# A change to a kernel

A Trainium2 kernel in raw Bass. Each change is traced through the code before it is run; then its result is given, and at the end why.

## The inputs

From the reference program:

~~~python
D_MODEL = 1024
BATCH = 1
SEQ = 512
DEPTH = 2
GRID_W = 64
CTX_LEN = 256
ROPE_BASE = 10000.0
ALPHA = (2 * DEPTH) ** 0.25
BETA = (8 * DEPTH) ** -0.25
N_EVEN = (DEPTH + 1) // 2
N_ODD = DEPTH // 2
Q_BLOCK = 128
EPS = 1e-5
NEG = -1e30
H_MLA = 8
MLA_NOPE = 64
MLA_ROPE = 32
MLA_V = 64
MLA_Q_LORA = 384
MLA_KV_LORA = 256
H_RET = 4
RET_DK = 128
RET_DV = 128
RET_CHUNK = 128
AB_IN = MLA_Q_LORA + MLA_KV_LORA + MLA_ROPE + 2 * H_RET * RET_DK + 2 * H_RET * RET_DV
AB_MIX = H_MLA * MLA_V + H_RET * RET_DV
H_M = 8
M_DK = 64
M_DV = 128
M_CHUNK = 64
CONV_W = 3
M_IN = 2 * H_M * M_DK + 2 * H_M * M_DV + 4 * H_M
M_MIX = H_M * M_DV
D_FF = -(-8 * D_MODEL // (3 * 256)) * 256
kernel_name = 'hybrid_mla_retention_mlstm_dit'
_drawn_inputs = setup_inputs
def setup_inputs(seed: int = 0) -> dict:
    key = jax.random.key(seed)
    ks = jax.random.split(key, 24)
    f32 = jnp.float32
    D = D_MODEL
    def nrm(k, shape, s):
        return s * jax.random.normal(k, shape, f32)
    ret_base = jnp.log1p(-(2.0 ** (-5.0 - jnp.arange(H_RET, dtype=f32))))
    f_lin = jnp.linspace(3.0, 6.0, H_M, dtype=f32)
    zeros_h = jnp.zeros((H_M,), f32)
    gate_base = jnp.stack([zeros_h, f_lin, zeros_h, f_lin])
    return {
        'x': nrm(ks[0], (BATCH, SEQ, D), 1.0),
        'c': nrm(ks[1], (BATCH, D), 1.0),
        'ctx': nrm(ks[2], (BATCH, CTX_LEN, D), 1.0),
        'c_ctx': nrm(ks[3], (D,), 1.0),
        'mod_w': nrm(ks[4], (DEPTH, D, 6 * D), 0.5 * D ** -0.5),
        'mod_b': nrm(ks[5], (DEPTH, 6 * D), 0.02),
        'ln_g': 1.0 + nrm(ks[6], (DEPTH, 2, D), 0.02),
        'ln_b': nrm(ks[7], (DEPTH, 2, D), 0.02),
        'ffn_w_in': nrm(ks[8], (DEPTH, D, 2 * D_FF), D ** -0.5),
        'ffn_w_out': nrm(ks[9], (DEPTH, D_FF, D), BETA * D_FF ** -0.5),
        'ab_w_in': nrm(ks[10], (N_EVEN, D, AB_IN), D ** -0.5),
        'mla_q_norm': 1.0 + nrm(ks[11], (N_EVEN, MLA_Q_LORA), 0.02),
        'mla_w_uq': nrm(ks[12], (N_EVEN, MLA_Q_LORA, H_MLA * (MLA_NOPE + MLA_ROPE)), MLA_Q_LORA ** -0.5),
        'mla_kv_norm': 1.0 + nrm(ks[13], (N_EVEN, MLA_KV_LORA), 0.02),
        'mla_w_ukv': nrm(ks[14], (N_EVEN, MLA_KV_LORA, H_MLA * (MLA_NOPE + MLA_V)), MLA_KV_LORA ** -0.5),
        'ret_log_decay': ret_base * (1.0 + nrm(ks[15], (N_EVEN, 2, H_RET), 0.05)),
        'ab_w_out': nrm(ks[16], (N_EVEN, AB_MIX, D), BETA * AB_MIX ** -0.5),
        'm_w_in': nrm(ks[17], (N_ODD, D, M_IN), D ** -0.5),
        'm_conv_w': nrm(ks[18], (N_ODD, CONV_W, 2 * H_M * M_DK), CONV_W ** -0.5),
        'm_conv_b': nrm(ks[19], (N_ODD, 2 * H_M * M_DK), 0.02),
        'm_gate_b': gate_base[None] + nrm(ks[20], (N_ODD, 4, H_M), 0.1),
        'm_norm_g': 1.0 + nrm(ks[21], (N_ODD, M_MIX), 0.02),
        'm_w_out': nrm(ks[22], (N_ODD, M_MIX, D), BETA * M_MIX ** -0.5),
    }
def setup_inputs(seed=0):
    import zlib
    import numpy as np
    out = dict(_drawn_inputs(seed))
    spreads = {}
    factors = {'ctx': 3.534,
     'c_ctx': 2.898,
     'mod_b': 4.931,
     'mla_q_norm': 8.0,
     'mla_w_uq': 8.0,
     'mla_kv_norm': 8.0,
     'mla_w_ukv': 3.29,
     'ret_log_decay': 3.245,
     'm_conv_b': 8.0,
     'm_norm_g': 8.0}
    for name, (base, spread) in spreads.items():
        noise = np.random.default_rng([zlib.crc32(name.encode()), seed]).standard_normal(out[name].shape)
        drawn = base * np.exp(spread * noise) if base else spread * noise
        out[name] = __import__('jax').numpy.asarray(drawn.astype(out[name].dtype))
    for name, factor in factors.items():
        out[name] = (out[name] * factor).astype(out[name].dtype)
    return out
~~~

## The kernel

This version passes the check below. Parts that the changes do not touch are left out, as marked.

~~~python
from contextlib import ExitStack
import numpy as np
import concourse.bass as bass
from concourse import mybir
F32 = mybir.dt.float32
F32R = mybir.dt.float32r
ALU = mybir.AluOpType
ACT = mybir.ActivationFunctionType
AX = mybir.AxisListType
P = 128
D = 1024
KD = D // P
LAT, CTX = 512, 256
T = LAT + CTX
TT = T // P
LT = LAT // P
GRID_W = 64
ROPE_BASE = 10000.0
DEPTH = 2
ALPHA = (2 * DEPTH) ** 0.25
EPS = 1e-5
# ... lines 22 to 26 left out
H_M, M_DK, M_DV = 8, 64, 128
# ... lines 28 to 41 left out
V_C, V_CC, V_LG, V_LB = 0, 8, 16, 48
V_QN, V_KVN, V_CW, V_CB, V_NG = 80, 83, 85, 109, 117
# ... lines 44 to 47 left out
K_ID, K_ONE, K_RR, K_RM = 0, 128, 256, 384
# ... lines 49 to 87 left out
def build(nc, x, c, ctx, c_ctx, mod_w, mod_b, ln_g, ln_b, ffn_w_in, ffn_w_out, ab_w_in, mla_q_norm, mla_w_uq,
# ... lines 89 to 91 left out
    def sb(name, shape, dt=F32, at=None):
        return (at or es).enter_context(nc.sbuf_tensor(name, shape, dt))
# ... lines 94 to 98 left out
    def sem(name):
        return es.enter_context(nc.semaphore(name))
    kc = sb("kc", [P, K_BASE])
    ident, ones = kc[:, K_ID:K_ID + P], kc[:, K_ONE:K_ONE + P]
    rot_ret, rot_mla = kc[:, K_RR:K_RR + P], kc[:, K_RM:K_RM + P]
    selx = under(("selx", [P, KD, T], F32R))
    xT = sb("xT", [P, KD, T])
    ring = sb("ring", [P, RING, UNIT])
    vcol = sb("vcol", [P, P])
# ... lines 108 to 112 left out
    again = sb("again", [P, 64])
    epsc = sb("epsc", [P, 1])
# ... lines 115 to 119 left out
    lnm, lnr, s1, s2 = (lnbuf[:, i, :] for i in range(4))
# ... lines 121 to 123 left out
    ph = phase()
# ... lines 125 to 148 left out
    ph = phase()
# ... lines 150 to 165 left out
    ph = phase()
# ... lines 167 to 198 left out
    ph = phase()
# ... lines 200 to 211 left out
    ph = phase()
# ... lines 213 to 225 left out
    ph = phase()
# ... lines 227 to 236 left out
    ph.close()
    def w_part(s, part):
        return wsplit[:, (s + 2) % RING, part, :]
# ... lines 240 to 250 stand in the diff
              ("out1", N_OUT), ("ffn1", N_FFN))
    NB = {}
    UB = {}
# ... lines 254 to 273 left out
    ZB = (0, KD + 3 * KD)
# ... lines 275 to 286 left out
    landed = [sem(f"landed{i}") for i in range(RING)]
    consts_in, tabs_in, x_in, wq_in, wkv_in, gate_in = (sem(s) for s in ("consts_in", "tabs_in", "x_in", "wq_in", "wkv_in", "gate_in"))
    unit_done = sem("unit_done")
    vec_T, vec_ev, scol_ok, xT_mm, xT_ev = (sem(s) for s in ("vec_T", "vec_ev", "scol_ok", "xT_mm", "xT_ev"))
    mod_row, mod_T = sem("mod_row"), sem("mod_T")
    mod_ev = sem("mod_ev")
    input_full, input_hi, input_lo, xa_done, gains_ok = (sem(s) for s in ("input_full", "input_hi", "input_lo", "xa_done", "gains_ok"))
    ln_sub, ln_subp = sem("ln_sub"), sem("ln_subp")
    ip_ev, sq_made, rms_mm, rms_ln, rms_ready, cq_norm = (sem(s) for s in ("ip_ev", "sq_made", "rms_mm", "rms_ln", "rms_ready", "cq_norm"))
    rope_mm, rope_ev, rope_done, rg_ready = (sem(s) for s in ("rope_mm", "rope_ev", "rope_done", "rg_ready"))
    strip_in, strip_exp = sem("strip_in"), sem("strip_exp")
    ret_s, ret_p, ret_o, ret_ev, ret_var, ret_rstd = (sem(s) for s in ("ret_s", "ret_p", "ret_o", "ret_ev", "ret_var", "ret_rstd"))
    mp_mm, mp_ev, mrope_mm, mrope_ev, mrope_done, qr_cp = (sem(s) for s in ("mp_mm", "mp_ev", "mrope_mm", "mrope_ev", "mrope_done", "qr_cp"))
    att_s, att_nmx, att_exp, att_t, att_tA, att_tB, att_o, att_n = (sem(s) for s in ("att_s", "att_nmx", "att_exp", "att_t", "att_tA", "att_tB", "att_o", "att_n"))
    oT_mm, oT_hi, oT_ev, z_ev = sem("oT_mm"), sem("oT_hi"), sem("oT_ev"), sem("z_ev")
    ln_sq, ln_sum1, ln_sum2, ln_mm, ln_mean, ln_var, ln_rstd, ln_norm, x_new = (sem(s) for s in ("ln_sq", "ln_sum1", "ln_sum2", "ln_mm", "ln_mean", "ln_var", "ln_rstd", "ln_norm", "x_new"))
    z_hi, z_lo, z_cols, late_gate = (sem(s) for s in ("z_hi", "z_lo", "z_cols", "late_gate"))
    hi_made, lo_made, ffn_tile, silu_done, h_done, uhi_done, ulo_done = (sem(s) for s in ("hi_made", "lo_made", "ffn_tile", "silu_done", "h_done", "uhi_done", "ulo_done"))
    kr_hi, qk_hi, qk_lo, att_r, att_p = (sem(s) for s in ("kr_hi", "qk_hi", "qk_lo", "att_r", "att_p"))
    gate_w, gate_mm, gate_ev, f_ev, conv_done, silu_ev, vg_ev, pad_ok = (sem(s) for s in ("gate_w", "gate_mm", "gate_ev", "f_ev", "conv_done", "silu_ev", "vg_ev", "pad_ok"))
    ls_in, ls_ln, rows_ok, floor_in, floor_ok, tr_mm, tr_ev = (sem(s) for s in ("ls_in", "ls_ln", "rows_ok", "floor_in", "floor_ok", "tr_mm", "tr_ev"))
    row_zero, nx_hi, nx_lo, wr_in, wr_exp, qr_in, qx_hi, qx_lo, sel_ok = (sem(s) for s in ("row_zero", "nx_hi", "nx_lo", "wr_in", "wr_exp", "qr_in", "qx_hi", "qx_lo", "sel_ok"))
    m_kt, m_kw, m_mb, mexp, msel, m_qb, m_q, m_s, m_p, m_u, m_st = (sem(s) for s in ("m_kt", "m_kw", "m_mb", "mexp", "msel", "m_qb", "m_q", "m_s", "m_p", "m_u", "m_st"))
# ... lines 310 to 316 stand in the diff
    RET_TILES = [(j, 0) for j in range(TT)] + [(j, 1) for j in range(LT, TT)]
    ATT_LAG = 3
    def paT_at(j, seg):
        return (j * LAT, LAT) if seg == 0 else (TT * LAT + (j - LT) * CTX, CTX)
# ... lines 321 to 331 left out
    M_SCALE, R_SCALE, A_SCALE = M_DK ** -0.5, RET_D ** -0.5, DQ ** -0.5
# ... lines 333 to 355 left out
    NORM_ENDS = (2, 4, 6, 8)
# ... lines 357 to 359 left out
    def _(sp):
        def unit(n, dst, src):
            sp.dma_start(dst, src).then_inc(landed[n % RING], 16)
        def slot_free(n):
            if n >= RING:
                direct, i = freed_by[n - RING]
                sp.wait_ge(unit_done if direct else lo_made, i + 1)
# ... lines 367 to 374 left out
        for f, c0 in enumerate(F_COLS):
# ... lines 376 to 380 left out
            if f == RING:
                sp.wait_ge(xT_mm, KD)
                sp.dma_start(cosR[:, :, :], consts[:, K_COSR:K_COSR + 2 * LAT].rearrange("p (a t) -> p a t", a=2)).then_inc(tabs_in, 16)
                sp.dma_start(cosM[:, :, :], consts[:, K_COSM:K_COSM + 2 * LAT].rearrange("p (a t) -> p a t", a=2)).then_inc(tabs_in, 16)
                sp.dma_start(rel[:, :], consts[:, K_REL:K_REL + REL_W]).then_inc(tabs_in, 16)
                sp.dma_start(lgc[:, 0, :], ret_log_decay[0].rearrange("a h -> (a h)").partition_broadcast(P)).then_inc(tabs_in, 16)
                w_q = mla_w_uq[0].rearrange("(k p) (h d) -> k p h d", p=P, h=H_MLA)
                for k in range(KQ):
                    for c0, a, b in ((Q_ROPE, NOPE, DQ), (Q_NOPE, 0, NOPE)):
                        dst = wuq[:, k, c0:c0 + H_MLA * (b - a)].rearrange("p (h d) -> p h d", h=H_MLA)
                        sp.dma_start(dst, w_q[k, :, :, a:b]).then_inc(wq_in, 16)
# ... lines 392 to 396 left out
        sp.wait_ge(unit_done, UB["in0"] + N_IN0)
        w_kv = mla_w_ukv[0].rearrange("(k p) (h d) -> k p h d", p=P, h=H_MLA)
        for k in range(KKV):
            for c0, a, b in ((KV_NOPE, 0, NOPE), (KV_V, NOPE, NOPE + MLA_V)):
                dst = wukv[:, k, c0:c0 + H_MLA * (b - a)].rearrange("p (h d) -> p h d", h=H_MLA)
                sp.dma_start(dst, w_kv[k, :, :, a:b]).then_inc(wkv_in, 16)
# ... lines 403 to 411 left out
        def ffn_units(l):
# ... lines 413 to 416 left out
            for third, (j0, nj) in enumerate(THIRDS):
                start = 0
                if third == 0:
# ... lines 420 to 425 left out
                with sp.Fori(start, nj // 2) as it:
                    for s in range(4):
                        sp.wait_ge(lo_made, it * 4 + (U + s - RING + 1))
# ... lines 429 to 431 left out
                with sp.Fori(0, 2) as it:
                    for s in range(4):
                        sp.wait_ge(lo_made, it * 4 + (U + s - RING + 1))
# ... lines 435 to 452 left out
        w_out = m_w_out[0].rearrange("(k p) n -> p k n", p=P)
        for m in range(KD):
            n = NB["out1"] + m
# ... lines 456 to 465 stand in the diff
        def loaded(n):
            pe.wait_ge(landed[n % RING], 16 * (n // RING + 1))
        pe.wait_ge(consts_in, 16 * 13)
        pe.transpose(half(0)[:, 0:96], brow[0:96, :], ident[0:96, 0:96])
        pe.transpose(half(1)[:, 0:V_ROWS], vrow[0:V_ROWS, :], ident[0:V_ROWS, 0:V_ROWS]).then_inc(vec_T, 1)
# ... lines 471 to 479 left out
        def mod_rows_stacked(l, g, bank, first=0, end=KD):
# ... lines 481 to 487 left out
        def mod_columns(l, g, pair):
            pe.wait_ge(mod_row, MOD_AT[l, g])
            for b in range(KD):
                mm = pe.transpose(pair[:, 2 * b:2 * b + 2], mrow[0:2, b * P:(b + 1) * P], ident[0:2, 0:2])
# ... lines 492 to 495 left out
        for k in range(KD):
# ... lines 497 to 499 left out
            for t in range(TT):
                mm = pe.transpose(PS[b][:, t * P:(t + 1) * P], xin[:, t, k * P:(k + 1) * P], ident)
# ... lines 502 to 573 left out
        def token_major(stage, i0, banks, wsp, h_hi, h_lo, ready):
            for q in range(4):
                i = i0 + q
                split_unit(stage, i)
                for k in (2 * q, 2 * q + 1):
                    w_hi, w_lo = (wsp[a][:, i % 2, 512 * (k % 2):512 * (k % 2) + 512] for a in range(2))
                    for t, b in banks:
                        if k == 0:
                            ready(b)
                        cols = slice(t * P, (t + 1) * P)
# ... lines 584 to 773 left out
        def ln_sums(i):
            l = i // 2
            for q, (src, ready, count) in enumerate(((s1, ln_sum1, i + 1), (s2, ln_sum2, KD * (i + 1)))):
                pe.wait_ge(ready, count)
                for a, b, _ in SEGS[l]:
                    mm = pe.matmul(ln_pairs(i)[q][:, a:b], ones, src[:, a:b], start=True, stop=True)
                mm.then_inc(ln_mm, 1)
        def ffn(l):
            U, J = FB[l], JB[l]
            z0 = ZB[l] + KD
            for third, (j0, nj) in enumerate(THIRDS):
# ... lines 785 to 792 left out
                if third == 0:
                    pe.wait_ge(z_cols, l + 1)
                    for s in range(4):
                        pe.wait_ge(lo_made, U + s + 1)
                        if s == 2:
                            pe.wait_ge(ln_mean, 2 * l + 1)
                        if s == 3:
                            pe.wait_ge(ln_var, 2 * l + 1)
# ... lines 801 to 824 left out
                with pe.Fori(0 if third else 2, nj // 2) as it:
                    for s in range(4):
                        if s % 2 == 0:
                            if third:
                                pe.wait_ge(z_ev, z0 + KD * third - 2 + s)
# ... lines 830 to 835 left out
                with pe.Fori(0, 2) as it:
                    for s in range(4):
                        if s < 2:
                            pe.wait_ge(h_done, J + nj - 1 + s + H_CREDIT)
                        pe.wait_ge(z_ev, it * 4 + (z0 + KD * third + s - 3))
# ... lines 841 to 900 left out
        for k in range(KD):
            split_unit("in1", 16 + k)
            for b in (4, 5, 6, 7, 0, 1, 2, 3):
                if k == 0:
                    pe.wait_ge(vg_ev, {2: 3, 3: 4, 0: 5, 1: 6}[b // 2])
                cols, c0 = slice((b // 2) * P, (b // 2 + 1) * P), 512 * (b % 2)
# ... lines 907 to 937 left out
        def m_scores(p):
            pe.wait_ge(mexp, 4 * p + 4)
            for c in range(LT):
                for b in range(2):
                    rows, cols = slice(M_DK * b, M_DK * (b + 1)), slice(c * P, (c + 1) * P)
# ... lines 943 to 957 left out
        def m_values(i):
# ... lines 959 to 965 left out
            cols = slice(c * P, (c + 1) * P)
# ... lines 967 to 969 left out
            for d in range(2):
                n = order_tile(d, c)
                for b in range(2):
                    rows = slice(M_DK * b, M_DK * (b + 1))
                    pe.matmul(dst(b, d), qs[rows, p % 2, d, cols], stt_[rows, p % 2, d, n, :], start=(d == 0), stop=False,
                              skip_group_check=True)
            for d in range(2):
                for b in range(2):
                    mm = pe.matmul(dst(b, d), pe_[:, p % 2, b, d, cols], mv[:, c, 2 * p + b, :], start=False, stop=True,
# ... lines 979 to 986 left out
        for p in range(1, NP + 1):
# ... lines 988 to 1002 left out
            if p == NP:
                for c in range(4):
                    if c % 2 == 0:
                        pe.wait_ge(mn_done, c // 2 + 1)
# ... lines 1007 to 1019 stand in the diff
        steps = 0
        def step(ins):
            nonlocal steps
            steps += 1
            ins.then_inc(act_step, 1)
            act.wait_ge(act_step, steps)
        rows = [(c[0], V_C, 8), (c_ctx, V_CC, 8), (ln_g.rearrange("l s n -> (l s n)"), V_LG, 32),
                (ln_b.rearrange("l s n -> (l s n)"), V_LB, 32), (mla_q_norm[0], V_QN, KQ), (mla_kv_norm[0], V_KVN, KKV),
                (m_conv_w[0].rearrange("w n -> (w n)"), V_CW, 24), (m_conv_b[0], V_CB, 8), (m_norm_g[0], V_NG, 8)]
        act.dma_start(kc[:, :], consts[:, 0:K_BASE]).then_inc(consts_in, 16)
        for src, at, nr in rows:
# ... lines 1031 to 1037 left out
        act.activation(scol[:, :], vcol[:, V_C:V_C + 16], ACT.Silu).then_inc(scol_ok, 1)
        def split_high(stage, i, w_hi, width=UNIT):
# ... lines 1040 to 1043 left out
            act.activation(w_hi[:, i % 2, :], ring[:, n % RING, :], ACT.Copy).then_inc(hi_made, 1)
        def next_input(i, hi, raw, scale, bias, ready, first, split=None):
            segs = ALL_SEGS if i < 3 else SEGS[1]
            split_after = {0: (0, 1), 2: (6, 7)}.get(i)
            for k in range(KD):
                act.wait_ge(ready, first + k + 1)
                for a, b, v in segs:
                    ins = act.activation(raw[:, k, a:b], xT[:, k, a:b], ACT.Identity, bias=bias(k, v), scale=scale(k, v))
                ins.then_inc(input_full, 1)
                act.wait_ge(input_full, KD * i + k + 1)
                act.activation(hi[:, k, 0:b], raw[:, k, 0:b], ACT.Copy).then_inc(input_hi, 1)
                if split_after is None:
                    split(k)
                elif k in split_after:
                    split(split_after.index(k))
# ... lines 1059 to 1062 left out
        def strips(h):
            b, lgf, lgb = h % 2, h, H_RET + h
            act.wait_ge(strip_in, 2 * h + 1)
            act.activation(strip[:, b, 0:REL_W], strip[:, b, 0:REL_W], ACT.Exp, scale=lgc[:, 0, lgf:lgf + 1])
            act.activation(strip[:, b, REL_W:], rel[:, 0:S2_W], ACT.Exp, scale=lgc[:, 0, lgf:lgf + 1], bias=lgc[:, 2, lgf:lgf + 1])
            act.activation(stripb, stripb, ACT.Exp, scale=lgc[:, 1, lgb:lgb + 1]).then_inc(strip_exp, 1)
        def strips_end(h):
            lgb = H_RET + h
            act.wait_ge(strip_in, 2 * h + 2)
            act.activation(stripb[:, 0:S2_W], rel[:, 0:S2_W], ACT.Exp, scale=lgc[:, 1, lgb:lgb + 1],
                           bias=lgc[:, 3, lgb:lgb + 1]).then_inc(strip_exp, 1)
        def inverse_rms(i, k):
            act.wait_ge(rms_mm, i + 1)
            act.activation(rms[:, i, :], PS[3][:, 0:T], ACT.Ln, scale=1.0 / (k * P), bias=epsc[:, :]).then_inc(rms_ln, 1)
            act.wait_ge(rms_ln, i + 1)
            act.activation(rms[:, i, :], rms[:, i, :], ACT.Exp, scale=-0.5).then_inc(rms_ready, 1)
        act.wait_ge(eps_ok, 1)
        for f in range(NF):
# ... lines 1081 to 1091 left out
            act.activation(dst, src, ACT.Copy).then_inc(ip_ev, 1)
# ... lines 1093 to 1101 left out
        for i in range(3):
            act.activation(rv[:, 2 * i:2 * i + 2, :], PS[i][:, :].rearrange("p (t d) -> p t d", t=2), ACT.Copy).then_inc(ip_ev, 1)
# ... lines 1104 to 1124 left out
        def att_high(h):
            ks_, qs_ = kss[h % 2], qss[h % 2]
            act.wait_ge(qr_cp, h + 1)
            if h < 2:
                act.activation(ks_[NOPE:DQ, 0, :], krope[NOPE:DQ, :], ACT.Copy).then_inc(kr_hi, 1)
# ... lines 1130 to 1132 left out
            act.activation(qs_[0:DQ, 0, :], qh[0:DQ, h, :], ACT.Copy).then_inc(qk_hi, 1)
        for m, (kind, i) in enumerate(MLA):
            if m == 3:
                act.wait_ge(ret_var, 1)
                step(act.activation(rrs[:, :], rmv[:, :, 1], ACT.Ln, bias=epsc[:, :]))
                act.activation(rrs[:, :], rrs[:, :], ACT.Exp, scale=-0.5).then_inc(ret_rstd, 1)
# ... lines 1139 to 1144 left out
            else:
                dst, scale = (qh, A_SCALE) if kind == "q_nope" else (kh, 1.0)
# ... lines 1147 to 1158 left out
        def att_copy(it):
# ... lines 1160 to 1164 left out
            act.activation(dst, PS[2][:, 0:LAT].rearrange("p (j q) -> p j q", q=P), ACT.Copy).then_inc(att_tA, 1)
# ... lines 1166 to 1172 left out
        def ln_square(i, m):
# ... lines 1174 to 1176 left out
            if KD * i + m >= 2:
                act.wait_ge(ln_sum2, KD * i + m - 1)
            act.activation(sq[:, m % 2, 0:NT[l]], xT[:, m, 0:NT[l]], ACT.Square).then_inc(ln_sq, 1)
        def layer_norm(i):
            l, nt = i // 2, NT[i // 2]
            act.activation(lnr[:, 0:1], epsc[:, :], ACT.Ln)
            act.wait_ge(ln_mm, 2 * i + 1)
            sums = ln_pairs(i)[0][:, 0:nt]
            act.activation(lnm[:, 0:nt], sums, ACT.Copy, scale=1.0 / D)
            act.activation(s1[:, 0:nt], sums, ACT.Square, scale=1.0 / D).then_inc(ln_mean, 1)
            act.wait_ge(ln_var, i + 1)
            step(act.activation(lnr[:, 0:nt], s2[:, 0:nt], ACT.Ln))
            act.activation(lnr[:, 0:nt], lnr[:, 0:nt], ACT.Exp, scale=-0.5).then_inc(ln_rstd, 1)
# ... lines 1190 to 1198 left out
        def ffn_split(l, u, s, width, n_of):
# ... lines 1200 to 1202 left out
            act.activation(w_part(s, 0)[:, 0:width], ring[:, (NB[f"ffn{l}"] + s) % RING, 0:width], ACT.Copy).then_inc(hi_made, 1)
# ... lines 1204 to 1232 left out
        def ffn(l):
# ... lines 1234 to 1238 left out
            def late_silu(j):
                act.wait_ge(late_gate, 2 * l + j + 1)
                for a, b, v in SEGS[l]:
                    ins = act.activation(sg[:, j, a:b], sg[:, j, a:b], ACT.Silu, bias=late_c[:, j, 1, 2 * v + 1:2 * v + 2])
                ins.then_inc(silu_done, 1)
            def late_u(j):
                act.wait_ge(h_done, JB[l] + j + 1 + H_CREDIT)
                act.activation(hidden(0, j)[0][:, 0:nt], hu[:, j, 0:nt], ACT.Copy).then_inc(uhi_done, 1)
# ... lines 1247 to 1257 left out
            for third, (j0, nj) in enumerate(THIRDS):
# ... lines 1259 to 1262 left out
                def high(it, jj):
# ... lines 1264 to 1266 left out
                    act.activation(dst, hu[:, jj, 0:nt], ACT.Copy).then_inc(uhi_done, 1)
                with act.Fori(0 if third else 1, nj // 2 - 1) as it:
# ... lines 1269 to 1282 left out
                for m in range(KD):
                    if m + 2 < KD:
                        split_static(V + m + 2, nj * P)
                    elif third < 2:
# ... lines 1287 to 1295 stand in the diff
        act.dma_start(wgr[:, :, :], m_w_in[0].rearrange("(k p) n -> p k n", p=P)[:, :, C_MG:C_MG + 4 * H_M]).then_inc(gate_in, 16)
        for g in range(4):
            act.dma_start(gb[32 * g:32 * g + H_M, :], m_gate_b[0, g].unsqueeze(1)).then_inc(gate_in, 16)
        act.dma_start(selr[0:NROW, :], consts[0:NROW, K_SEL:K_SEL + SEL_W]).then_inc(gate_in, 16)
# ... lines 1300 to 1303 left out
        for g, dst in enumerate((li, gt, li, gt)):
            act.activation(dst[0:H_M, g // 2, :], PS[3][32 * g:32 * g + H_M, 0:T], ACT.Identity,
                           bias=gb[32 * g:32 * g + H_M, :]).then_inc(gate_ev, 1)
        def conv_in(f):
# ... lines 1308 to 1314 left out
            ins = act.activation(cpad[:, f % 2, 1:1 + LAT], PS[f % 3][:, 0:LAT], ACT.Copy)
            if f >= 4:
                ins = act.activation(cpad[:, f % 2, LAT + 3:T + 3], PS[f % 3][:, LAT:T], ACT.Copy)
            ins.then_inc(f_ev, 1)
        def conv_out(f):
            act.wait_ge(conv_done, f + 1)
            bias = vcol[:, V_CB + f:V_CB + f + 1]
            if f < 4:
                act.activation(mq[:, f, :], cacc[:, f % 2, 0:LAT], ACT.Silu, bias=bias).then_inc(silu_ev, 1)
            else:
                act.activation(mk[:, f - 4, 0:LAT], cacc[:, f % 2, 0:LAT], ACT.Silu, bias=bias)
                act.activation(mk[:, f - 4, LAT:T], cacc[:, f % 2, LAT + 2:T + 2], ACT.Silu, bias=bias).then_inc(silu_ev, 1)
# ... lines 1327 to 1329 left out
        step(act.activation(lf[0:H_M, :, :], gbc[0:H_M, :, :], ACT.Exp))
        act.activation(lf[0:H_M, :, :], lf[0:H_M, :, :], ACT.Ln, bias=onec[0:H_M, :]).then_inc(ls_ln, 1)
# ... lines 1332 to 1338 left out
        act.activation(gbc[0:H_M, :, 0:LAT], gbc[0:H_M, :, 0:LAT], ACT.Exp, scale=-1.0).then_inc(floor_ok, 1)
# ... lines 1340 to 1344 left out
        step(act.activation(qr[0:H_M, :, :], qr[0:H_M, :, :], ACT.Exp))
        act.wait_ge(row_zero, 2)
        act.activation(qx[0:H_M, :, :], qr[0:H_M, :, :], ACT.Copy).then_inc(qx_hi, 1)
        act.wait_ge(rows_ok, 1)
        act.activation(nx[0:H_M, :, :], negm[0:H_M, :, :], ACT.Copy).then_inc(nx_hi, 1)
        act.activation(selx[0:NROW, 0:SEL_W // (T - LAT), LAT:T], selr[0:NROW, :].rearrange("p (k n) -> p k n", n=T - LAT),
                       ACT.Copy).then_inc(sel_ok, 1)
        pairs = ((0, 1, 2), (3, 0, 1))
        for g in range(2):
            for i in range(10 + 4 * g, 14 + 4 * g):
                split_high("in1", i, whi1)
            for i, b in enumerate(pairs[g]):
                for q in range(2):
                    ins = act.activation(mv[:, 2 * i + q, 4 * g:4 * g + 4, 0:M_DV],
                                         half(2 * b + q).rearrange("p (h d) -> p h d", h=4), ACT.Copy)
# ... lines 1360 to 1366 left out
        def m_inverse_std(i):
            act.wait_ge(mvar, i + 1)
            cols = slice(LT * NORM_ENDS[i - 1] if i else 0, LT * NORM_ENDS[i])
            step(act.activation(mrs[:, cols], mmv[:, cols, 1], ACT.Ln, bias=epsc[:, :]))
            act.activation(mrs[:, cols], mrs[:, cols], ACT.Exp, scale=-0.5).then_inc(mrstd, 1)
        def m_exps(p, b):
# ... lines 1373 to 1376 left out
            for d in range(2):
                for c in range(LT):
                    cols = slice(c * P, (c + 1) * P)
                    ins = act.activation(pe_[:, p % 2, b, d, cols], half(d)[:, cols], ACT.Exp, bias=acol[:, d, c, h:h + 1])
# ... lines 1381 to 1387 left out
            if p >= 2:
                m_inverse_std(p - 2)
            if p < NP:
                m_exps(p, 1)
# ... lines 1392 to 1405 stand in the diff
        def step(ins):
            nonlocal steps
            steps += 1
            ins.then_inc(dve_step, 1)
            dve.wait_ge(dve_step, steps)
# ... lines 1411 to 1413 left out
        dve.memset(epsc[:, :], EPS).then_inc(eps_ok, 1)
        dve.wait_ge(vec_T, 1)
        dve.tensor_copy(vcol[:, 0:V_ROWS], half(1)[:, 0:V_ROWS]).then_inc(vec_ev, 1)
        dve.tensor_copy(modb[:, :], half(0)[:, 0:96])
        for k in range(KD):
            dve.wait_ge(xT_mm, k + 1)
            dve.tensor_copy(xT[:, k, :], PS[1 + k % 2][:, 0:T]).then_inc(xT_ev, 1)
# ... lines 1421 to 1430 left out
        def mod_columns(l, g, pair):
# ... lines 1432 to 1434 left out
            for v in range(2):
                dst = modc[:, l, g, :, :].rearrange("p b v -> p v b")[:, v, :]
                if g in (1, 4):
                    ins = dve.scalar_tensor_tensor(dst, src[:, v, :], 1.0, modb[:, at:at + KD], ALU.add, ALU.add)
                else:
                    ins = dve.tensor_tensor(dst, src[:, v, :], modb[:, at:at + KD], ALU.add)
# ... lines 1441 to 1451 left out
        def gains(i):
            l, g0 = ((0, 3), (1, 0), (1, 3))[i]
            for v in range(2):
                sc, sh = modc[:, l, g0 + 1, :, v], modc[:, l, g0, :, v]
                dve.tensor_tensor(gain[:, i, 0, :, v], sc, vcol[:, V_LG + KD * i:V_LG + KD * (i + 1)], ALU.mult)
# ... lines 1457 to 1463 stand in the diff
        step(ins)
        for c in range(KQ + KKV):
            i = 0 if c < KQ else 1
            dve.wait_ge(rms_ready, i + 1)
            dve.scalar_tensor_tensor(cqkv[:, c, :], cqkv[:, c, :], vcol[:, V_QN + c:V_QN + c + 1], rms[:, i, :],
                                     ALU.mult, ALU.mult).then_inc(cq_norm, 1)
        def rope(r, bank, X, tab, tmp, lo, hi, mm, ev, done):
            dve.wait_ge(mm, r + 1)
            dve.tensor_tensor(tmp[lo:hi, :], bank[lo:hi, :], tab[lo:hi, 1, :], ALU.mult).then_inc(ev, 1)
            step(dve.tensor_tensor(X, X, tab[lo:hi, 0, :], ALU.mult))
            dve.tensor_tensor(X, X, tmp[lo:hi, :], ALU.add).then_inc(done, 1)
# ... lines 1475 to 1482 left out
        def strips_args(h):
# ... lines 1484 to 1486 left out
            dve.tensor_scalar(a, rel[:, :], -far, 0.0, ALU.add, ALU.max)
            dve.tensor_scalar(stripb, rel[:, :], -far, 0.0, ALU.add, ALU.min).then_inc(strip_in, 1)
        def strips_mask(h):
# ... lines 1490 to 1492 left out
            step(dve.scalar_tensor_tensor(stripb, rel[:, :], far, stripb, ALU.is_le, ALU.mult))
            dve.tensor_tensor(a, a, stripb, ALU.add).then_inc(strip_in, 1)
        def strips_sum(h):
            dve.wait_ge(strip_exp, 2 * h + 2)
            step(dve.tensor_tensor(strip[:, h % 2, REL_W:], strip[:, h % 2, REL_W:], stripb[:, 0:S2_W], ALU.add))
# ... lines 1498 to 1504 left out
        def ret_weigh(h):
            if h >= 2:
                dve.wait_ge(ret_o, h - 1)
            for i, (j, seg) in enumerate(RET_TILES):
# ... lines 1509 to 1575 left out
        def att_inverse(it):
            dve.wait_ge(att_exp, it + 1)
            dve.reciprocal(den[:, 1, it:it + 1], den[:, 0, it:it + 1]).then_inc(att_r, 1)
# ... lines 1579 to 1617 left out
        def ln_sum(i, m, z):
            nt = NT[i // 2]
            dve.wait_ge(z_ev, z)
            if m == 0:
                ins = dve.tensor_copy(s1[:, 0:nt], xT[:, m, 0:nt])
            else:
                ins = dve.tensor_tensor(s1[:, 0:nt], s1[:, 0:nt], xT[:, m, 0:nt], ALU.add)
            if m == KD - 1:
                ins.then_inc(ln_sum1, 1)
            else:
                step(ins)
        def layer_norm(i, parts=None, mod=None, mod2=None, between=None):
            nt = NT[i // 2]
            dve.wait_ge(ln_mm, 2 * i + 2)
            dve.wait_ge(ln_mean, i + 1)
            step(dve.scalar_tensor_tensor(s2[:, 0:nt], ln_pairs(i)[1][:, 0:nt], 1.0 / D, s1[:, 0:nt], ALU.mult, ALU.subtract))
            dve.tensor_scalar(s2[:, 0:nt], s2[:, 0:nt], 0.0, EPS, ALU.max, ALU.add).then_inc(ln_var, 1)
            def centre(k):
                dve.tensor_tensor(xT[:, k, 0:nt], xT[:, k, 0:nt], lnm[:, 0:nt], ALU.subtract).then_inc(ln_sub, 1)
            for k in range(LEAD):
                centre(k)
            dve.wait_ge(ln_rstd, i + 1)
            for k in range(KD):
                if k < SUB_DVE:
                    dve.wait_ge(ln_sub, SUB_DVE * i + k + 1)
                else:
                    dve.wait_ge(ln_subp, (KD - SUB_DVE) * i + k - SUB_DVE + 1)
                dve.tensor_tensor(xT[:, k, 0:nt], xT[:, k, 0:nt], lnr[:, 0:nt], ALU.mult).then_inc(ln_norm, 1)
                if k + LEAD < SUB_DVE:
                    centre(k + LEAD)
                if parts and k >= 2:
                    low_chunk(i + 1, k - 2, *parts)
                if between:
                    between(k)
                if mod and k == 2:
                    mod_rows(*mod, PS[2])
                if mod and k == 6:
                    mod_columns(*mod, PS[2])
            if parts:
                if mod2:
                    mod_rows(*mod2, PS[3])
                low_chunk(i + 1, KD - 2, *parts)
                if mod2:
                    mod_columns(*mod2, PS[3])
                low_chunk(i + 1, KD - 1, *parts)
# ... lines 1663 to 1668 left out
        def late_tile(l, j, g, dst):
            nt, nc_ = NT[l], 2 * (2 - l)
            step(dve.tensor_copy(late_c[:, j, g, 0:nc_], PS[2 * j + g][:, LATE_COL[l]:LATE_COL[l] + nc_]))
            for a, b, at, v in LATE_TOKENS[l]:
                ins = dve.scalar_tensor_tensor(dst[:, a:b], lnm[:, a:b], late_c[:, j, g, 2 * v:2 * v + 1],
                                               PS[2 * j + g][:, at:at + b - a], ALU.mult, ALU.add)
            step(ins)
            return dve.tensor_tensor(dst[:, 0:nt], dst[:, 0:nt], lnr[:, 0:nt], ALU.mult)
# ... lines 1677 to 1679 left out
        def late_values(l, j):
            dve.wait_ge(uhi_done, JB[l] + j - 1 + U_CREDIT)
            step(late_tile(l, j, 0, hu[:, j, :]))
        def late_product(l, j):
            dve.wait_ge(silu_done, JB[l] + j + 1)
            for a, b, v in SEGS[l]:
                ins = dve.scalar_tensor_tensor(hu[:, j, a:b], hu[:, j, a:b], late_c[:, j, 0, 2 * v + 1:2 * v + 2], sg[:, j, a:b],
                                               ALU.add, ALU.mult)
# ... lines 1688 to 1692 left out
        def out_projection(l, in_lo):
            nt = NT[l]
            for c in range(KD):
# ... lines 1696 to 1699 left out
                else:
                    ins = dve.scalar_tensor_tensor(in_lo[:, c, 0:nt], oT_bank(l, c)[:, 0:nt], vcol[:, V_NG + c:V_NG + c + 1], hi,
                                                   ALU.mult, ALU.subtract)
                ins.then_inc(oT_ev, 1)
            for v in range(2 - l):
                g_at, b_at = NT[l] + 2 * v, NT[l] + 2 * v + 1
                g_, b_ = gain[:, 2 * l, 0, :, v], gain[:, 2 * l, 1, :, v]
                step(dve.tensor_scalar(zhi[:, :, g_at], g_, -1.0, None, ALU.mult))
                step(dve.tensor_copy(zhi[:, :, b_at], b_))
# ... lines 1709 to 1711 left out
            for m in range(KD):
# ... lines 1713 to 1715 left out
                if m >= 1:
                    late_low(l, m - 1)
                    ln_sum(2 * l, m - 1, ZB[l] + m)
            late_low(l, KD - 1)
            ln_sum(2 * l, KD - 1, ZB[l] + KD)
            parts = {3: late_gates, 4: late_values, 5: late_product, 7: late_rest}
# ... lines 1722 to 1727 stand in the diff
            for third, (j0, nj) in enumerate(THIRDS):
                with dve.Fori(0 if third else 1, nj // 2) as it:
                    for jj in range(2):
                        dve.wait_ge(silu_done, it * 2 + (J + jj + 1))
# ... lines 1732 to 1734 left out
                        j = it * 2 + jj
                        hi = uhi[:, bass.ds(j, 1), 0:nt].rearrange("p a t -> p (a t)")
                        lo = ulo[:, bass.ds(j, 1), 0:nt].rearrange("p a t -> p (a t)")
# ... lines 1738 to 1758 stand in the diff
        z_, g_, b_ = gt[0:H_M, :, :], gbc[0:H_M, :, :], lf[0:H_M, :, :]
        dve.scalar_tensor_tensor(g_, z_, -1.0, z_, ALU.mult, ALU.min).then_inc(ls_in, 1)
        def conv(f):
# ... lines 1762 to 1766 left out
            def tap(i):
                return vcol[:, V_CW + 8 * i + f:V_CW + 8 * i + f + 1]
            step(dve.tensor_scalar(y, cpad[:, f % 2, 1:1 + w], tap(1), None, ALU.mult))
            step(dve.scalar_tensor_tensor(y, cpad[:, f % 2, 0:w], tap(0), y, ALU.mult, ALU.add))
            dve.scalar_tensor_tensor(y, cpad[:, f % 2, 2:2 + w], tap(2), y, ALU.mult, ALU.add).then_inc(conv_done, 1)
        dve.wait_ge(ls_ln, 1)
        step(dve.scalar_tensor_tensor(b_, z_, 0.0, b_, ALU.min, ALU.subtract))
        def scan(dst, src, d, op, init):
            for a, b in ((LAT, T), (0, LAT)):
                sl = slice(a, b) if d == 0 else slice(b - 1, a - 1 if a else None, -1)
                step(dve.tensor_tensor_scan(dst[0:H_M, d, sl], src[0:H_M, d, sl], src[0:H_M, d, sl], init, op, ALU.bypass))
# ... lines 1778 to 1780 left out
        for d in range(2):
            scan(gbc, lf, d, ALU.add, 0.0)
        conv(1)
        step(dve.tensor_tensor(li[0:H_M, :, :], li[0:H_M, :, :], g_, ALU.subtract))
# ... lines 1785 to 1788 left out
        dve.tensor_tensor(gbc[0:H_M, :, 0:LAT], gbc[0:H_M, :, 0:LAT], gt[0:H_M, :, 0:LAT], ALU.add).then_inc(floor_in, 1)
# ... lines 1790 to 1793 left out
        later = slice(P, LAT), slice(0, LAT - P)
        first = slice(0, P), slice(LAT - P, LAT)
        sent = slice(0, LAT - P), slice(P, LAT)
        unsent = slice(LAT - P, LAT), slice(0, P)
# ... lines 1798 to 1891 left out
        for p in range(1, NP + 1):
# ... lines 1893 to 1896 left out
            if p >= 2:
                step(m_stats(i - 1))
# ... lines 1899 to 1911 left out
        step(m_stats(LT * NP - 1))
# ... lines 1913 to 1919 left out
        step(ins)
        cols = slice((H_M - 2) * M_DV, H_M * M_DV)
        dve.wait_ge(mn_done, NP - 1)
        dve.tensor_tensor(mo[:, :, cols], mo[:, :, cols], hb[:, :, cols], ALU.mult).then_inc(mn_done, 1)
# ... lines 1924 to 1932 stand in the diff
            pool.wait_ge(input_full, k + 1)
            pool.tensor_scalar(xT[:, k, 0:T], xT[:, k, 0:T], ALPHA, None, ALU.mult).then_inc(xa_done, 1)
        def residual_chunk(i, k):
            nt = NT[(i + 1) // 2]
            pool.wait_ge(input_full, KD * (i + 1) + k + 1)
            pool.tensor_scalar(xT[:, k, 0:nt], xT[:, k, 0:nt], again[:, KD * i + k:KD * i + k + 1],
                               again[:, 32 + KD * i + k:32 + KD * i + k + 1], ALU.mult, ALU.add).then_inc(xa_done, 1)
        def layer_norm(i):
            nt = NT[i // 2]
            pool.wait_ge(ln_mean, i + 1)
            for k in range(SUB_DVE, KD):
                pool.tensor_tensor(xT[:, k, 0:nt], xT[:, k, 0:nt], lnm[:, 0:nt], ALU.subtract).then_inc(ln_subp, 1)
# ... lines 1945 to 1953 left out
        def out_projection(l, wsp):
            split_low(f"out{l}", 0, wsp[:, 0], wsp[:, 1])
            split_low(f"out{l}", 1, wsp[:, 0], wsp[:, 1])
            for m in range(KD):
# ... lines 1958 to 1961 left out
                ln_sum(2 * l, m)
            for v in (2, 3):
                ffn_low(l, FB[l] + v + 1, v, UNIT)
            layer_norm(2 * l)
        def ln_sum(i, m):
            nt = NT[i // 2]
            pool.wait_ge(ln_sq, KD * i + m + 1)
            if m == 0:
                pool.tensor_copy(s2[:, 0:nt], sq[:, 0, 0:nt]).then_inc(ln_sum2, 1)
            else:
                pool.wait_ge(ln_sum2, KD * i + m)
                pool.tensor_tensor(s2[:, 0:nt], s2[:, 0:nt], sq[:, m % 2, 0:nt], ALU.add).then_inc(ln_sum2, 1)
        def ffn(l):
# ... lines 1975 to 1987 left out
            low(FB[l] + full + 1, 0, w)
            low(FB[l] + full + 2, 1, w)
            for m in range(KD):
# ... lines 1991 to 1997 stand in the diff
                scale_chunk(i - 2)
        pool.wait_ge(xa_done, KD)
        for i in range(N_ATT):
            pool.wait_ge(att_r, i + 1)
# ... lines 2002 to 2039 left out
        def m_normalise(p):
# ... lines 2041 to 2048 left out
            cols = slice(2 * p * M_DV, (2 * p + 2) * M_DV)
            pool.tensor_tensor(mo[:, :, cols], mo[:, :, cols], hb[:, :, cols], ALU.mult).then_inc(mn_done, 1)
        m_select(0, 0)
        m_select(0, 1)
        for p in range(1, NP + 1):
            i = LT * (p - 1)
            if p < NP:
                m_select(p, 0)
            if p < NP:
                m_select(p, 1)
            if p >= 2:
# ... lines 2060 to 2065 stand in the diff
        'm_gate_b', 'm_norm_g', 'm_w_out']
def kernel(**inputs):
    import concourse.bacc as _bacc
    from concourse.bass_utils import run_bass_kernel_spmd as _run
# ... lines 2070 to 2078 left out
    args.append(nc.dram_tensor("out", (1, LAT, D), F32, kind="ExternalOutput").ap())
# ... lines 2080 to 2082 left out
~~~

## The check

Each version is built for the chip and then run in the instruction-level simulator with its race detector on. The run must end, and the outputs must be finite and agree with the reference within bounds. A version can fail by a data race, a semaphore race, a deadlock, NaN or inf, wrong values, a read of memory that it has not written, or a refusal by the build. The simulator fills memory that was never written with NaN and refuses most reads of bytes that still belong to an earlier tile.

## Change 1, to the kernel above

~~~diff
--- before.py
+++ after.py
@@ -240,11 +240,21 @@
     def hidden(third, j):
         return (u0[:, 0, :], u0[:, 1, :]) if third == 0 and j == 0 else (uhi[:, j, :], ulo[:, j, :])
     ph = phase()
+    zfin = sb("zfin", [P, KD, LAT], at=ph)
+    mgf = sb("mgf", [P, 2, LAT], at=ph)
+    bfin = sb("bfin", [P, D], at=ph)
     orow = sb("orow", [P, LT, D], at=ph)
+    fs = lnr[:, 0:40]
+    FIN_POOL = (KD - 2, KD - 1)
+    FIN_ORDER = (0, 1, 2, 3, 6, 4, 7, 5)
+    FIN_ACT, FIN_DVE = ((0, 0), (1, 0), (3, 1)), ((2, 0), (3, 0), (0, 1), (1, 1), (2, 1))
+    FIN_OUT = (("d", 2, 0), ("p", 0, 0), ("d", 3, 0), ("d", 0, 1), ("p", 1, 0), ("d", 1, 1), ("d", 2, 1), ("p", 3, 1))
     ph.close()
     PS = [es.enter_context(nc.psum_tensor(f"ps{i}", [P, 1024], F32)) for i in range(4)]
     def half(i):
         return PS[i // 2][:, 512 * (i % 2):512 * (i % 2) + 512]
+    def fin_bank(t, q):
+        return half(2 * t + 1 - q)
     N_IN0, N_OUT, N_FFN, N_IN1 = 22, KD, sum(2 * nj + KD for _, nj in THIRDS), 24
     STAGES = (("mod00", KD), ("mod01", KD), ("in0", N_IN0), ("mod03", KD), ("mod04", KD), ("mod02", KD), ("mod10", KD),
               ("mod11", KD), ("mod05", KD), ("mod14", KD), ("mod15", KD), ("out0", N_OUT), ("ffn0", N_FFN), ("mod12", KD), ("mod13", KD), ("in1", N_IN1),
@@ -310,7 +320,8 @@
     m_o, m_num, mvar, mrstd, mn_done = (sem(s) for s in ("m_o", "m_num", "mvar", "mrstd", "mn_done"))
     eps_ok, ones_ok = sem("eps_ok"), sem("ones_ok")
     out_mm, out_st = sem("out_mm"), sem("out_st")
-    out_ev = [sem("out_ev_even"), sem("out_ev_odd")]
+    b_in, zg_made, mg_made, zc_dve, zc_pool, fin_rstd = (sem(s) for s in ("b_in", "zg_made", "mg_made", "zc_dve", "zc_pool", "fin_rstd"))
+    fin_scaled, fin_pool, fin_dve = sem("fin_scaled"), sem("fin_pool"), sem("fin_dve")
     dve_step, act_step, pool_step = sem("dve_step"), sem("act_step"), sem("pool_step")
     F_COLS = [0, P, 2 * P, 3 * P, 4 * P, C_KR] + [C_RQ + P * i for i in range(4)] + [C_RK + P * i for i in range(4)]
     NF = len(F_COLS)
@@ -456,10 +467,13 @@
             slot_free(n)
             unit(n, view(n % RING, KD), w_out[:, :, m * P:(m + 1) * P])
         ffn_units(1)
-        for t in range(LT):
-            sp.wait_ge(out_ev[t % 2], t // 2 + 1)
-            sp.dma_start(out[0, t * P:(t + 1) * P, :], orow[:, t, :]).then_inc(out_st, 16)
-        sp.wait_ge(out_st, 16 * LT)
+        made = {"d": 0, "p": 0}
+        for by, t, q in FIN_OUT:
+            made[by] += 1
+            sp.wait_ge(fin_dve if by == "d" else fin_pool, made[by])
+            cols = slice(512 * q, 512 * (q + 1))
+            sp.dma_start(out[0, t * P:(t + 1) * P, cols], orow[:, t, cols]).then_inc(out_st, 16)
+        sp.wait_ge(out_st, 16 * len(FIN_OUT))
     @block.tensor
     def _(pe):
         pe.sem_inc(ffn_tile, TILE_CREDIT)
@@ -1007,13 +1021,26 @@
                     turn_chunk(1, c, m_source)
         out_projection(1, m_source, hlo_out1, wsp_out1)
         ffn(1)
-        ln_sums(3)
-        pe.wait_ge(ln_rstd, 4)
-        for k in range(KD):
-            pe.wait_ge(x_new, k + 1)
+        pe.wait_ge(ln_sum1, 4)
+        pe.matmul(half(0), ones, s1[:, 0:LAT], start=True, stop=True).then_inc(ln_mm, 1)
+        for t in range(LT):
+            pe.matmul(half(2)[:, t:t + 1], s1[:, t * P:(t + 1) * P], ones[:, 0:1], start=True, stop=True)
+        pe.wait_ge(ln_sum2, KD * 4)
+        for t in range(LT):
+            mm = pe.matmul(half(2)[:, LT + t:LT + t + 1], s2[:, t * P:(t + 1) * P], ones[:, 0:1], start=True, stop=True)
+        mm.then_inc(ln_mm, 1)
+        for k in FIN_ORDER:
+            if k in FIN_POOL:
+                pe.wait_ge(zc_pool, FIN_POOL.index(k) + 1)
+            else:
+                pe.wait_ge(zc_dve, k + 1)
+            if k == FIN_ORDER[4]:
+                pe.wait_ge(ln_var, 4)
+                pe.wait_ge(ln_mean, 4)
+                pe.wait_ge(zc_dve, 4)
             for t in range(LT):
-                mm = pe.transpose(PS[t][:, k * P:(k + 1) * P], xT[:, k, t * P:(t + 1) * P], ident)
-                if k == KD - 1:
+                mm = pe.transpose(fin_bank(t, k // 4)[:, (k % 4) * P:(k % 4 + 1) * P], zfin[:, k, t * P:(t + 1) * P], ident)
+                if k in (FIN_ORDER[3], FIN_ORDER[7]):
                     mm.then_inc(out_mm, 1)
     @block.scalar
     def _(act):
@@ -1287,9 +1314,17 @@
                         split_static(V + m + 2, UNIT)
                     if third == 2:
                         ln_square(2 * l + 1, m)
+                    if third == 2 and l == 1:
+                        if m == 0:
+                            act.dma_start(bfin[:, :], ln_b[1, 1].partition_broadcast(P)).then_inc(b_in, 16)
+                        if m == KD - 2:
+                            act.activation(fs[:, 32:33], epsc[:, :], ACT.Sqrt)
+                        g = V_LG + KD * 3 + m
+                        act.activation(zfin[:, m, :], xT[:, m, 0:LAT], ACT.Copy, scale=vcol[:, g:g + 1]).then_inc(zg_made, 1)
                 V += KD
                 J += nj
-            layer_norm(2 * l + 1)
+            if l == 0:
+                layer_norm(1)
         out_projection(0, wsp_out0[:, 0])
         ffn(0)
         act.wait_ge(lo_made, SB["in1"])
@@ -1392,14 +1427,16 @@
         m_inverse_std(NP - 1)
         out_projection(1, wsp_out1[:, 0])
         ffn(1)
-        for k in range(KD):
-            act.wait_ge(ln_norm, KD * 3 + k + 1)
-            g, b = V_LG + KD * 3 + k, V_LB + KD * 3 + k
-            act.activation(xT[:, k, 0:LAT], xT[:, k, 0:LAT], ACT.Identity, bias=vcol[:, b:b + 1],
-                           scale=vcol[:, g:g + 1]).then_inc(x_new, 1)
-        for t in (0, 2):
-            act.wait_ge(out_mm, t + 1)
-            act.activation(orow[:, t, :], PS[t][:, :], ACT.Copy).then_inc(out_ev[t % 2], 1)
+        act.wait_ge(ln_mm, 7)
+        for i, k in enumerate(FIN_POOL):
+            act.activation(mgf[:, i, :], half(0), ACT.Copy, scale=again[:, KD * 3 + k:KD * 3 + k + 1]).then_inc(mg_made, 1)
+        act.activation(lnm[:, 0:LAT], half(0), ACT.Copy).then_inc(ln_mean, 1)
+        act.wait_ge(ln_var, 4)
+        act.activation(fs[:, 16:20], fs[:, 12:16], ACT.Sqrt).then_inc(ln_rstd, 1)
+        act.wait_ge(fin_rstd, 1)
+        for t, q in FIN_ACT:
+            act.wait_ge(out_mm, LT * q + t + 1)
+            act.activation(orow[:, t, 512 * q:512 * (q + 1)], fin_bank(t, q), ACT.Copy, scale=fs[:, 20 + t:21 + t]).then_inc(fin_scaled, 1)
     @block.vector
     def _(dve):
         steps = 0
@@ -1457,7 +1494,9 @@
                 step(dve.tensor_tensor(gain[:, i, 1, :, v], sc, vcol[:, V_LB + KD * i:V_LB + KD * (i + 1)], ALU.mult))
                 ins = dve.tensor_tensor(gain[:, i, 1, :, v], gain[:, i, 1, :, v], sh, ALU.add)
             ins.then_inc(gains_ok, 1)
-        dve.tensor_scalar(again[:, :], vcol[:, V_LG:V_LG + 64], ALPHA, None, ALU.mult)
+        dve.tensor_scalar(again[:, 0:KD * 3], vcol[:, V_LG:V_LG + KD * 3], ALPHA, None, ALU.mult)
+        dve.tensor_scalar(again[:, KD * 3:KD * 4], vcol[:, V_LG + KD * 3:V_LG + KD * 4], -1.0 / D, None, ALU.mult)
+        dve.tensor_scalar(again[:, 32:64], vcol[:, V_LB:V_LB + 32], ALPHA, None, ALU.mult)
         dve.wait_ge(tabs_in, 16 * 4)
         for i, f in ((1, -1.0), (2, float(P)), (3, 640.0)):
             ins = dve.tensor_scalar(lgc[:, i, :], lgc[:, 0, :], f, None, ALU.mult)
@@ -1722,6 +1761,31 @@
             layer_norm(2 * l, (hhi, hlo, hlo_raw), between=lambda k: parts[k](l, 0) if k in parts else None)
             for part in (late_gates, late_values, late_product, late_rest):
                 part(l, 1)
+        def final_norm():
+            dve.wait_ge(ln_mm, 7)
+            for k in range(FIN_POOL[0]):
+                dve.wait_ge(zg_made, k + 1)
+                if k == 4:
+                    dve.wait_ge(ln_mean, 4)
+                sums = half(0) if k < 4 else lnm[:, 0:LAT]
+                dve.scalar_tensor_tensor(zfin[:, k, :], sums, again[:, KD * 3 + k:KD * 3 + k + 1], zfin[:, k, :],
+                                         ALU.mult, ALU.add).then_inc(zc_dve, 1)
+                if k == 2:
+                    dve.wait_ge(ln_mm, 8)
+                    step(dve.tensor_copy(fs[:, 0:8], half(2)[:, 0:2 * LT]))
+                    step(dve.scalar_tensor_tensor(fs[:, 8:12], fs[:, 0:4], -1.0 / (D * D), fs[:, 0:4], ALU.mult, ALU.mult))
+                    step(dve.scalar_tensor_tensor(fs[:, 12:16], fs[:, 4:8], 1.0 / D, fs[:, 8:12], ALU.mult, ALU.add))
+                    dve.tensor_scalar(fs[:, 12:16], fs[:, 12:16], 0.0, EPS, ALU.max, ALU.add).then_inc(ln_var, 1)
+                if k == 3:
+                    dve.wait_ge(ln_rstd, 4)
+                    dve.reciprocal(fs[:, 20:24], fs[:, 16:20]).then_inc(fin_rstd, 1)
+            dve.wait_ge(fin_rstd, 1)
+            dve.wait_ge(b_in, 16)
+            for t, q in FIN_DVE:
+                dve.wait_ge(out_mm, LT * q + t + 1)
+                cols = slice(512 * q, 512 * (q + 1))
+                dve.scalar_tensor_tensor(orow[:, t, cols], fin_bank(t, q), fs[:, 20 + t:21 + t], bfin[:, cols],
+                                         ALU.mult, ALU.add).then_inc(fin_dve, 1)
         def ffn(l):
             nt = NT[l]
             V, J, z0 = 0, JB[l], ZB[l] + KD
@@ -1738,21 +1802,21 @@
                         dve.tensor_tensor(lo, hu[:, jj, 0:nt], hi.bitcast(F32), ALU.subtract).then_inc(ulo_done, 1)
                 V += 2 * nj
                 for m in range(KD):
+                    if third == 2 and m >= 1:
+                        ln_sum(2 * l + 1, m - 1, z0 + 2 * KD + m)
                     dve.wait_ge(ffn_tile, FT[l] + V + m + 1 + TILE_CREDIT)
                     if third == 0:
                         dve.wait_ge(xa_done, KD * (2 * l + 1) + m + 1)
                     else:
                         dve.wait_ge(z_ev, z0 + KD * (third - 1) + m + 1)
                     z_update(l, 5, m, PS[m % 4])
-                    if third == 2 and m >= 1:
-                        ln_sum(2 * l + 1, m - 1, z0 + 2 * KD + m)
                 V += KD
                 J += nj
             ln_sum(2 * l + 1, KD - 1, z0 + 3 * KD)
             if l == 0:
                 layer_norm(1, (hT1, hlo1, hlo1_raw), (1, 2), (1, 3))
             else:
-                layer_norm(3)
+                final_norm()
         out_projection(0, hx[:, 1])
         ffn(0)
         dve.wait_ge(gate_ev, 4)
@@ -1924,9 +1988,6 @@
         gains(2)
         out_projection(1, hlo_out1)
         ffn(1)
-        for t in (1, 3):
-            dve.wait_ge(out_mm, t + 1)
-            dve.tensor_copy(orow[:, t, :], PS[t][:, :]).then_inc(out_ev[t % 2], 1)
     @block.gpsimd
     def _(pool):
         def scale_chunk(k):
@@ -1991,7 +2052,8 @@
                 if m + 2 < KD:
                     low(FB[l] + full + m + 3, (m + 2) % 4, w)
                 ln_sum(2 * l + 1, m)
-            layer_norm(2 * l + 1)
+            if l == 0:
+                layer_norm(1)
         for i in range(N_IN0):
             split_low("in0", i, wsp_in0[:, 0], wsp_in0[:, 1])
             if 2 <= i < 2 + KD:
@@ -2060,6 +2122,15 @@
                 m_normalise(p - 2)
         out_projection(1, wsp_out1)
         ffn(1)
+        for i, k in enumerate(FIN_POOL):
+            pool.wait_ge(zg_made, k + 1)
+            pool.wait_ge(mg_made, i + 1)
+            pool.tensor_tensor(zfin[:, k, :], zfin[:, k, :], mgf[:, i, :], ALU.add).then_inc(zc_pool, 1)
+        pool.wait_ge(b_in, 16)
+        for i, (t, q) in enumerate(FIN_ACT):
+            pool.wait_ge(fin_scaled, i + 1)
+            cols = slice(512 * q, 512 * (q + 1))
+            pool.tensor_tensor(orow[:, t, cols], orow[:, t, cols], bfin[:, cols], ALU.add).then_inc(fin_pool, 1)
     es.close()
 _INS = ['x', 'c', 'ctx', 'c_ctx', 'mod_w', 'mod_b', 'ln_g', 'ln_b', 'ffn_w_in', 'ffn_w_out', 'ab_w_in', 'mla_q_norm',
         'mla_w_uq', 'mla_kv_norm', 'mla_w_ukv', 'ret_log_decay', 'ab_w_out', 'm_w_in', 'm_conv_w', 'm_conv_b',
~~~

### Trace

1. Hunks in order.
 - - Phase: `zfin` (16 KiB per partition), `mgf` (4) and `bfin` (4) are added ahead of `orow` (16) in its phase; `fs = lnr[:, 0:40]`; `fin_bank(t, q)` is half 2t+1-q.
 - Semaphores: `out_ev` is replaced by nine new ones.
 - SP: eight half-row stores follow `FIN_OUT`.
 - PE: row sums into half(0), column sums into half(2), then transposes of `zfin`.
 - ACT: scaled copies into `zfin` in the last FFN third, the `bfin` load, a Sqrt tail; the final `layer_norm` goes.
 - DVE: `again` is split in three, `final_norm` is added, `ln_sum` moves before `z_update`.
 - Pool: `layer_norm(3)` goes; two centring adds and three bias adds come.

2. Arithmetic. `again[:, 24:32]` becomes -g/D. Does a residual still need ALPHA*g there? `residual_chunk(i, k)` waits `KD * (i + 1) + k + 1` on `input_full`, so it belongs to the inputs after norms 0 to 2 and uses columns 0 to 23. The biases in 32:64 keep ALPHA, from vcol 48..79 as before. ACT writes g*x; adding sum*(-g/D) gives g*(x-mean). For the variance, fs[8:12] = -(sum/D)^2 and fs[12:16] = sumsq/D + fs[8:12], clamped, plus EPS; Sqrt then reciprocal gives the factor. The bias lies along columns after the transpose, which is how `bfin`, one row broadcast to 128 partitions, is laid out. The values are right.

3. Moved `ln_sum`. For m=1 in the last third it waits `z_ev` z0+17, which `z_update` of m=0 completes. For m=7 the wait is z0+23, met by m=6; the trailing call waits z0+24. Each awaited update precedes the wait in DVE's program, so no cycle arises. `ln_sum1` reaches 4 once, at the trailing call.

4. Sums on PE. `pe.wait_ge(ln_sum1, 4)` follows all eight `z_ev` updates of the last third, so the DVE reads of `PS[m % 4]` are finished before half(0) and half(2) are overwritten. Norms 0 to 2 leave `ln_mm` at 6; the first matmul makes 7. For t=0 the lhsT is s1[:, 0:128], rhs one column and the output [128,1]; t=3 writes column 3. `ln_sum2` of 32 is Pool's last sum; columns 4 to 7 follow and the last makes `ln_mm` 8. Does each start=True spoil its neighbours in the bank? The Trainium skill's PSUM page says `first_mm` clears bits and not data, and nothing accumulates here. No value is lost.

5. Centring on DVE. k=0: wait `ln_mm` 7, `zg_made` 1, write zfin[:,0], `zc_dve` 1. k=2: wait `ln_mm` 8, then a stepped chain to `ln_var` 4. k=3: update, `zc_dve` 4, then wait `ln_rstd` 4. k=4 waits `ln_mean` 4 and switches to `lnm`. k=5 ends with `zc_dve` 6. ACT meanwhile waits 7, writes mgf 0 and 1 and `lnm` (`ln_mean` 4), waits `ln_var` 4, takes the square root (`ln_rstd` 4). DVE supplies `ln_var` before asking for `ln_rstd`, so the two do not block each other. Pool does k=6 and 7 after `zg_made` 7, 8 and `mg_made` 1, 2. No chunk is centred twice.

6. PE transposes. k=0..3 go to halves 1, 3, 5, 7 and `out_mm` reaches 4 at k=3. Then k=6 waits `zc_pool` 1, `ln_var` 4, `ln_mean` 4 and `zc_dve` 4 before writing halves 0, 2, 4, 6. Are the statistics in half(0) and half(2) still being read? The DVE copy of half(2) precedes `ln_var`, ACT's three reads end by `ln_mean`, and DVE's k<4 reads end by `zc_dve` 4. All are covered. The rest are k=4 (`zc_dve` 5), 7 (`zc_pool` 2) and 5 (`zc_dve` 6); `out_mm` goes to 5..8 at k=5. This matches `LT * q + t + 1`.

7. Simultaneous readers of half(0). After `ln_mm` 7 ACT reads half(0) for `mgf` and `lnm` while DVE reads it for k=0..3, with no order until k=4. Is that a conflict? The PSUM page measures ScalarE-read with VectorE-read in one bank and quadrant as a collision on silicon, so on the chip this spot is hazardous. The check, however, is the simulator's race detector; two reads change no bytes and either order gives the same values. Whether it flags read-read bank overlap is not printed. This stays as the chief open risk.

8. Other bank pairs. In the tail ACT reads halves 1, 3 and 6; DVE reads 5, 7, 0, 2, 4. These are disjoint. PE writes even halves while q=0 odd halves are read. During the column sums PE writes half(2) while DVE and ACT read half(0), a different bank.

9. Early writes into the `orow` phase. ACT writes zfin[:, m] and the DMA writes `bfin` while PE may still run later down-projection tiles. Could these addresses hold `uhi`, `ulo` or `wsplit`? The FFN phase's allocations and `phase()` are left out, so the overlap cannot be formed. The three new buffers before `orow` total 24 KiB, the size of one [P, 8, 768] F32 tile; that alone proves nothing. `mgf` and `orow` are written only after `ln_sum1` 4, when the last down tile has been consumed.

10. `zfin` source. `ln_square(3, m)` precedes the copy on ACT and needs the finished xT chunk; its wait is among omitted lines. Nobody rewrites xT afterwards, because the final `layer_norm` calls and ACT's last gain and bias loop on xT are removed. The `bfin` load has `b_in` 16, awaited by DVE and Pool.

11. `fs` in `lnr`. ACT's fs[:, 32] warm-up happens at m=6 of the last third, after DVE's late tiles used `lnr`. It touches a column no other code reads. DVE's fs[0:16] has `step` between dependent writes; ACT reads 12:16 after `ln_var`, and both engines read 20:24 after `fin_rstd`. The overwrite of `lnm` follows `ln_mm` 7, hence all late reads.

12. Output. "d" entries (2,0),(3,0),(0,1),(1,1),(2,1) equal `FIN_DVE`; "p" entries (0,0),(1,0),(3,1) equal `FIN_ACT`. Together they are eight distinct blocks. Pool waits `fin_scaled` 1..3 before the in-place add; SP waits `fin_pool` and `fin_dve` counts, then 128 on `out_st`.

13. Operand rules. Pool touches only SBUF (`zfin`, `mgf`, `orow`, `bfin`). Each DVE instruction has one PSUM tensor input. Removed waits on `x_new`, `out_ev` and `ln_norm` 25..32 left together with their producers.

14. Weighing. Counts, values and bank releases close. The riskiest new access is the transpose into half(0), closed by the `ln_mean`, `ln_var` and `zc_dve` 4 waits. What remains is the concurrent ACT/DVE read of half(0) and the unseen phase overlap of `zfin` and `bfin`; either would surface as a data race. Neither is shown to fail by the printed lines, so a pass is expected.

Verdict before the run: it passes the check (chance of passing: 68 in 100).

### Result

The version failed with a data race.

~~~text
PsumBankConflict: PSUM bank conflict (core 0): DVE READ(ps0) and the earlier Activation READ(ps0) both use PSUM bank 0, partitions 0-31, and nothing orders them: the earlier instruction is Activation instruction #798 and engine DVE is only synchronized with Activation instructions through #788.
Prior Instruction I-10351 : ACT Activation out=[dt.float32@lnbuf_set:[[4608, 128], [1, 512]]] in=[dt.float32@ps0_set:[[1024, 128], [1, 512]], 0, 1, 0] func=ActivationFunctionType.Copy  update:S[ln_mean]++1
Current Instruction I-12589 : DVE TensorScalarPtr wait:S[zg_made]>=1 out=[dt.float32@zfin_set:[[4096, 128], [1, 512]]] in=[dt.float32@ps0_set:[[1024, 128], [1, 512]], dt.float32@again_set+24:[[64, 128], [1, 1]], dt.float32@zfin_set:[[4096, 128], [1, 512]]] op0=AluOpType.mult reverse0=False op1=AluOpType.add reverse1=False apply_transpose=False is_tensor_scalar_addr=False is_scalar_tensor_tensor=True is_tensor_tensor_scan=False negate_second_output=False  update:S[zc_dve]++1
~~~

## Trying a fix

Steps 7 and 14 already found this. The earlier ACT read of `ps0` is instruction #798, updating `ln_mean`; DVE, at the k=0 read updating `zc_dve`, is ordered only through ACT #788. DVE needs `ln_mean` 4 before its first read, not at k=4.

~~~diff
--- before.py
+++ after.py
@@ -1766,5 +1766,5 @@
             for k in range(FIN_POOL[0]):
                 dve.wait_ge(zg_made, k + 1)
-                if k == 4:
+                if k == 0:
                     dve.wait_ge(ln_mean, 4)
                 sums = half(0) if k < 4 else lnm[:, 0:LAT]
~~~

`ln_mean` 4 comes from ACT's third and last read of half(0), so all DVE reads now follow all three. ACT reaches it after `ln_mm` 7 without needing DVE, so no cycle appears, and `lnm` stays ready for k=4 and 5. PE's existing waits still cover the bank's reuse. The tail's ACT and DVE banks are disjoint. What remains is a fault behind this one, perhaps `orow` over buffers whose allocations are left out. Chance of passing: 87 in 100.

The patched version passed the check.

The run confirms the ordering: the patched version passes in the simulator, though it was not run on a chip. It cures the fault, since DVE's first `half(0)` read in `final_norm` now follows ACT's three. It gives up the overlap of ACT's copies with DVE's centring of k = 0 to 3. The `k < 4` source switch stays, and the printed code shows no second place to mend.

## Why change 1 failed

The deciding rule is in the Trainium skill's PSUM page: two engines on one bank and 32-partition quadrant at the same time conflict, reads against reads included. Before the change, ACT alone copied the row sums out of PSUM, and DVE centred from `lnm` after waiting for `ln_mean`. On a chip, overlapping reads would risk `PSUM_COLLISION` and wrong data, as that page measures. This kernel was not run on a chip.

The trace in hindsight. Step 7 found the exact pair and even cited the measured read-read collision, then discounted it: "two reads change no bytes and either order gives the same values". It left open whether the detector flags read-read bank overlap, yet the equal values it leaned on do not settle that, because the page counts reads against reads as a collision. Step 14 kept the pair open, yet it named another access as riskiest and expected a pass because the printed lines did not show a failure; they did show the two reads unordered.

Step 9's statement that `mgf` is written only after the last down tile holds through `ln_mm` 7. The phase overlap it left open is in the patched version too, whose layout is unchanged, and that version passed.

Step 11 says the fs[:, 32] warm-up comes "after DVE's late tiles used `lnr`"; the ordering lines are not all printed, so that was stated too firmly. Its "a column no other code reads" is too wide: the earlier DVE reads of `lnr[:, 0:nt]` take in column 32, which is why that order matters. Step 13 says that each DVE instruction has one PSUM tensor input; at most one is right, since the `lnm` updates at k = 4 and 5 have none.

To carry over. When a change lets two engines access one PSUM bank and 32-partition quadrant, even at different columns, check that something orders the two accesses; the absence of a write does not make the pair safe.
